# A change to a kernel

A Trainium2 kernel in Tile for eight cores. Each change is traced through the code before it is run; then its result is given, and at the end why.

## The reference

~~~python
import jax, jax.numpy as jnp
from jax import lax
import numpy as np
D_MODEL = 1024
BATCH = 1
SEQ = 512
DEPTH = 1
HEAD_DIM = 64
N_HEADS_SB = 8
N_HEADS_FOX = 8
D_SB = N_HEADS_SB * HEAD_DIM
D_FOX = N_HEADS_FOX * HEAD_DIM
D_MIX = D_SB + D_FOX
D_IN = 3 * D_SB + 3 * D_FOX + N_HEADS_FOX
D_FF = 2816
D_PLE = 256
BLOCK_Q = 128
EPS = 1e-6
FFN_RES_WEIGHT = 0.5
FORGET_BIAS_INIT = 3.0
kernel_name = "hybrid_stickbreak_fox_macaron_block"
def rms_norm(x, g):
    xf = x.astype(jnp.float32)
    y = xf * lax.rsqrt(jnp.mean(xf * xf, axis=-1, keepdims=True) + EPS)
    return (y * g.astype(jnp.float32)).astype(x.dtype)
def swiglu(h, w_gate, w_up, w_down):
    return (jax.nn.silu(h @ w_gate) * (h @ w_up)) @ w_down
def split_heads(t, n_heads):
    b, s, _ = t.shape
    return t.reshape(b, s, n_heads, HEAD_DIM).transpose(0, 2, 1, 3)
def merge_heads(t):
    b, h, s, d = t.shape
    return t.transpose(0, 2, 1, 3).reshape(b, s, h * d)
def stick_breaking_block(q_blk, k_pre, v_pre, q_start):
    n_q = q_blk.shape[2]
    n_k = k_pre.shape[2]
    z = jnp.einsum('bhqd,bhkd->bhqk', q_blk.astype(jnp.float32), k_pre.astype(jnp.float32)) * (HEAD_DIM ** -0.5)
    t_idx = q_start + jnp.arange(n_q)[:, None]
    s_idx = jnp.arange(n_k)[None, :]
    causal = s_idx < t_idx
    log_1m_beta = jnp.where(causal, jax.nn.log_sigmoid(-z), 0.0)
    tail = lax.cumsum(log_1m_beta, axis=3, reverse=True) - log_1m_beta
    a = jnp.where(causal, jnp.exp(jax.nn.log_sigmoid(z) + tail), 0.0)
    return jnp.einsum('bhqk,bhkd->bhqd', a, v_pre.astype(jnp.float32))
def forgetting_block(q_blk, k_pre, v_pre, fcum_q, fcum_k, q_start):
    n_q = q_blk.shape[2]
    n_k = k_pre.shape[2]
    logits = jnp.einsum('bhqd,bhkd->bhqk', q_blk.astype(jnp.float32), k_pre.astype(jnp.float32)) * (HEAD_DIM ** -0.5)
    logits = logits + fcum_q[..., :, None] - fcum_k[..., None, :]
    t_idx = q_start + jnp.arange(n_q)[:, None]
    s_idx = jnp.arange(n_k)[None, :]
    logits = jnp.where(s_idx <= t_idx, logits, -jnp.inf)
    w = jax.nn.softmax(logits, axis=-1)
    return jnp.einsum('bhqk,bhkd->bhqd', w, v_pre.astype(jnp.float32))
def token_mixer(h, w_in, b_forget, sb_group_g, fox_group_g, w_out):
    b, s, _ = h.shape
    proj = h @ w_in
    o = np.cumsum([0, D_SB, D_SB, D_SB, D_FOX, D_FOX, D_FOX, N_HEADS_FOX])
    q_sb = split_heads(proj[..., o[0]:o[1]], N_HEADS_SB)
    k_sb = split_heads(proj[..., o[1]:o[2]], N_HEADS_SB)
    v_sb = split_heads(proj[..., o[2]:o[3]], N_HEADS_SB)
    q_fx = split_heads(proj[..., o[3]:o[4]], N_HEADS_FOX)
    k_fx = split_heads(proj[..., o[4]:o[5]], N_HEADS_FOX)
    v_fx = split_heads(proj[..., o[5]:o[6]], N_HEADS_FOX)
    f_logit = proj[..., o[6]:o[7]].astype(jnp.float32) + b_forget.astype(jnp.float32)
    fcum = lax.cumsum(jax.nn.log_sigmoid(f_logit), axis=1).transpose(0, 2, 1)
    outs_sb, outs_fx = [], []
    for i in range(s // BLOCK_Q):
        s0 = i * BLOCK_Q
        s1 = s0 + BLOCK_Q
        outs_sb.append(stick_breaking_block(q_sb[:, :, s0:s1], k_sb[:, :, :s1], v_sb[:, :, :s1], s0))
        outs_fx.append(forgetting_block(q_fx[:, :, s0:s1], k_fx[:, :, :s1], v_fx[:, :, :s1],
                                        fcum[:, :, s0:s1], fcum[:, :, :s1], s0))
    o_sb = merge_heads(jnp.concatenate(outs_sb, axis=2))
    o_fx = merge_heads(jnp.concatenate(outs_fx, axis=2))
    merged = jnp.concatenate([rms_norm(o_sb, sb_group_g), rms_norm(o_fx, fox_group_g)], axis=-1)
    return merged.astype(h.dtype) @ w_out
def setup_float32(seed: int = 0) -> dict:
    key = jax.random.key(0)
    ks = iter(jax.random.split(key, 32))
    def dense(shape, fan_in):
        return jax.random.normal(next(ks), (DEPTH,) + shape, jnp.float32) * (fan_in ** -0.5)
    def gain(dim):
        return 1.0 + 0.02 * jax.random.normal(next(ks), (DEPTH, dim), jnp.float32)
    inp = {}
    inp["x"] = jax.random.normal(next(ks), (BATCH, SEQ, D_MODEL), jnp.float32)
    inp["p"] = jax.random.normal(next(ks), (DEPTH, BATCH, SEQ, D_PLE), jnp.float32)
    inp["ffn1_pre_g"] = gain(D_MODEL)
    inp["ffn1_w_gate"] = dense((D_MODEL, D_FF), D_MODEL)
    inp["ffn1_w_up"] = dense((D_MODEL, D_FF), D_MODEL)
    inp["ffn1_w_down"] = dense((D_FF, D_MODEL), D_FF)
    inp["ffn1_post_g"] = gain(D_MODEL)
    inp["mix_pre_g"] = gain(D_MODEL)
    inp["w_in"] = dense((D_MODEL, D_IN), D_MODEL)
    inp["b_forget"] = FORGET_BIAS_INIT + 0.5 * jax.random.normal(next(ks), (DEPTH, N_HEADS_FOX), jnp.float32)
    inp["sb_group_g"] = gain(D_SB)
    inp["fox_group_g"] = gain(D_FOX)
    inp["w_out"] = dense((D_MIX, D_MODEL), D_MIX)
    inp["mix_post_g"] = gain(D_MODEL)
    inp["ffn2_pre_g"] = gain(D_MODEL)
    inp["ffn2_w_gate"] = dense((D_MODEL, D_FF), D_MODEL)
    inp["ffn2_w_up"] = dense((D_MODEL, D_FF), D_MODEL)
    inp["ffn2_w_down"] = dense((D_FF, D_MODEL), D_FF)
    inp["ffn2_post_g"] = gain(D_MODEL)
    inp["ple_pre_g"] = gain(D_MODEL)
    inp["w_ple_gate"] = dense((D_MODEL, D_MODEL), D_MODEL)
    inp["w_ple_proj"] = dense((D_PLE, D_MODEL), D_PLE)
    inp["ple_post_g"] = gain(D_MODEL)
    return inp
def reference_float32(x, p, ffn1_pre_g, ffn1_w_gate, ffn1_w_up, ffn1_w_down, ffn1_post_g,
              mix_pre_g, w_in, b_forget, sb_group_g, fox_group_g, w_out, mix_post_g,
              ffn2_pre_g, ffn2_w_gate, ffn2_w_up, ffn2_w_down, ffn2_post_g,
              ple_pre_g, w_ple_gate, w_ple_proj, ple_post_g):
    for i in range(DEPTH):
        f1 = swiglu(rms_norm(x, ffn1_pre_g[i]), ffn1_w_gate[i], ffn1_w_up[i], ffn1_w_down[i])
        x = x + FFN_RES_WEIGHT * rms_norm(f1, ffn1_post_g[i])
        m = token_mixer(rms_norm(x, mix_pre_g[i]), w_in[i], b_forget[i],
                        sb_group_g[i], fox_group_g[i], w_out[i])
        x = x + rms_norm(m, mix_post_g[i])
        f2 = swiglu(rms_norm(x, ffn2_pre_g[i]), ffn2_w_gate[i], ffn2_w_up[i], ffn2_w_down[i])
        x = x + FFN_RES_WEIGHT * rms_norm(f2, ffn2_post_g[i])
        gate = jax.nn.sigmoid(rms_norm(x, ple_pre_g[i]) @ w_ple_gate[i])
        e = gate * (p[i] @ w_ple_proj[i])
        x = x + rms_norm(e, ple_post_g[i])
    return x
_drawn_inputs = setup_float32
def setup_float32(seed=0):
    import zlib
    import numpy as np
    out = dict(_drawn_inputs(seed))
    spreads = {}
    factors = {'ffn1_pre_g': 3.938,
     'ffn1_post_g': 5.565,
     'mix_pre_g': 3.333,
     'sb_group_g': 23.919,
     'fox_group_g': 24.442,
     'mix_post_g': 12.32,
     'ffn2_pre_g': 24.019,
     'ffn2_post_g': 37.685,
     'ple_pre_g': 33.9,
     'ple_post_g': 24.111}
    for name, (base, spread) in spreads.items():
        noise = np.random.default_rng([zlib.crc32(name.encode()), seed]).standard_normal(out[name].shape)
        drawn = base * np.exp(spread * noise) if base else spread * noise
        out[name] = __import__('jax').numpy.asarray(drawn.astype(out[name].dtype))
    for name, factor in factors.items():
        out[name] = (out[name] * factor).astype(out[name].dtype)
    return out
def setup_inputs():
    return {k: jnp.asarray(v).astype(jnp.bfloat16) for k, v in setup_float32(0).items()}
def reference(**inputs):
    out = reference_float32(**{k: v.astype(jnp.float32) for k, v in inputs.items()})
    return jax.tree.map(lambda v: v.astype(jnp.bfloat16), out)
~~~

## The kernel

This version passes the check below. Parts that the changes do not touch are left out, as marked.

~~~python
import concourse.bass as bass
from concourse import mybir
from concourse.libnrt import PhysicalAddress, get_dma_mask_from_physical, logical_to_physical_core_id
AF = mybir.ActivationFunctionType
ALU = mybir.AluOpType
BF = mybir.dt.bfloat16
F16 = mybir.dt.float16
F32 = mybir.dt.float32
EPS = 1e-6
ACT_SCALE = 2.0 ** -6
NEG = -1.0e30
AGC = ((0, 1), (1, 4), (4, 8))
RSC = ((0, 2), (2, 5), (5, 7), (7, 8))
LN_SET = "natural_log_exp_and_others"
def input_shard_spec():
    a = ("core_a", "core_b", "hbm")
    spec = {
        "p": (None, None, a, None),
        "b_forget": (None, a),
    }
    for n in ("ffn1", "ffn2"):
        spec[n + "_w_gate"] = (None, None, a)
        spec[n + "_w_up"] = (None, None, a)
        spec[n + "_w_down"] = (None, a, None)
    return spec
class Kernel:
    def __init__(self, tc, ins, outs, pool, pp):
        self.tc, self.nc, self.ins, self.out = tc, tc.nc, ins, outs[0]
        self.pool, self.pp = pool, pp
        self.n = 0
    def sb(self, shape, dt, name, tag=None):
        return self.pool.tile(shape, dt, name=name, tag=tag or name)
    def after(self, later, earlier):
        self.tc.add_manual_dep(
            later.ins,
            earlier.ins.name,
            mybir.DependencyInfo(mybir.DependencyClass.Sync, mybir.DependencyReason.DATA),
            reason="load order",
        )
    def mm(self, out, lhsT, rhs, start, stop, share=False):
        return self.nc.tensor.matmul(out, lhsT, rhs, start=start, stop=stop, skip_group_check=share)
    def buffers(self):
        sb = self.sb
        self.B = [self.pp.tile([128, 512], F32, name=f"bank{i}") for i in range(8)]
        self.rs = {}
        self.ag = {}
        for n in (1, 2):
            self.rs[n] = [sb([128, 8, b - a, 64], F16, f"rsin{n}_{a}") for a, b in RSC]
            self.ag[n] = [sb([128, b - a, 8, 64], F16, f"agin{n}_{a}") for a, b in AGC]
        self.oin = sb([128, 8, 64], F16, "oin")
        self.fin = sb([128, 8, 512], BF, "fin")
    def shared(self):
        t = self.rs[1] + self.ag[1] + [self.oin] + self.ag[2] + self.rs[2] + [self.fin]
        return [x[:] for x in t]
    def consts(self):
        nc, sb = self.nc, self.sb
        g = nc.gpsimd
        self.identb = sb([128, 128], BF, "identb")
        self.ident = sb([128, 128], F16, "ident")
        self.onesb = sb([128, 128], BF, "onesb")
        self.blkb = sb([128, 128], BF, "blkb")
        self.eps = sb([128, 1], F32, "eps")
        self.epss = sb([128, 1], F32, "epss")
        self.un = sb([128, 128], F16, "un")
        self.negones = sb([128, 128], F16, "negones")
        self.masksb = sb([128, 128], BF, "masksb")
        self.maskfx = sb([128, 128], BF, "maskfx")
        self.tri = sb([128, 512], BF, "tri")
        self.pair = sb([128, 128], F32, "pair")
        self.one32 = sb([1, 1], F32, "one32")
        nc.vector.memset(self.one32[:], 1.0)
        v = nc.vector
        v.memset(self.eps[:], EPS)
        v.memset(self.epss[:], EPS * ACT_SCALE * ACT_SCALE)
        self.wrm = sb([128, 512], BF, "wrm")
        self.twosb = sb([128, 128], BF, "twosb")
        v.memset(self.onesb[:], 1.0)
        v.memset(self.wrm[:], 0.0)
        v.memset(self.ident[:], 1.0)
        v.memset(self.twosb[:], 2.0)
        def sel(t, base, mult, step, op, fill, n=128):
            g.affine_select(out=t, in_=t, pattern=[[step, n]], compare_op=op, fill=fill, base=base, channel_multiplier=mult)
        sel(self.ident[:], 0, 1, -1, ALU.is_equal, 0.0)
        v.tensor_copy(self.identb[:], self.ident[:])
    def consts_late(self):
        nc = self.nc
        g, v = nc.gpsimd, nc.vector
        def sel(t, base, mult, step, op, fill, n=128):
            g.affine_select(out=t, in_=t, pattern=[[step, n]], compare_op=op, fill=fill, base=base, channel_multiplier=mult)
        g.memset(self.un[:], -1.0)
        sel(self.un[:], 0, 1, -1, ALU.is_ge, 0.0)
# ... lines 92 to 95 left out
        sel(self.maskfx[:], 0, 1, -1, ALU.is_ge, NEG)
        g.memset(self.tri[:], 1.0)
        sel(self.tri[:], 0, -1, 1, ALU.is_ge, 0.0, 512)
        g.memset(self.blkb[:], 0.0)
        g.memset(self.blkb[0:64, 0:64], 1.0)
        g.memset(self.blkb[64:128, 64:128], 1.0)
        g.memset(self.fin[:], 0.0)
        g.memset(self.pair[:], 0.0)
        for b in (-64, 0, 64):
            sel(self.pair[:], b, 1, -1, ALU.not_equal, 1.0 / 1024)
    def load_first(self):
        nc, sb, ins = self.nc, self.sb, self.ins
        x = ins["x"]
        self.x = [sb([128, 1024], BF, f"x{i}", f"early{i}") for i in range(4)]
        self.gpre = sb([8, 128], BF, "gpre")
        self.wg, self.wu, self.wd = {}, {}, {}
        def ldx(i, h=None, eng=None):
            c = slice(0, 1024) if h is None else slice(h * 512, h * 512 + 512)
            (eng or nc.sync).dma_start(out=self.x[i][:, c], in_=x[0, i * 128:(i + 1) * 128, c])
        ldx(0, 0)
# ... lines 116 to 124 left out
    def alloc_ffn(self, n):
        self.wg[n] = [self.sb([128, 2, 352], BF, f"wg{n}_{j}", f"wg{j}") for j in range(4)]
        self.wu[n] = [self.sb([128, 2, 352], BF, f"wu{n}_{j}", f"wu{j}") for j in range(4)]
        self.wd[n] = self.sb([128, 3, 1024], BF, f"wd{n}", "wd")
    def load_gu(self, n, j):
        nc = self.nc
        r = slice(j * 256, (j + 1) * 256)
        a = nc.sync.dma_start(out=self.wg[n][j][:], in_=self.ins[f"ffn{n}_w_gate"][0, r, :].rearrange("(k p) f -> p k f", p=128))
        nc.sync.dma_start(out=self.wu[n][j][:], in_=self.ins[f"ffn{n}_w_up"][0, r, :].rearrange("(k p) f -> p k f", p=128))
        return a
    def load_down(self, n):
        nc = self.nc
        w = self.ins[f"ffn{n}_w_down"]
        a = nc.sync.dma_start(out=self.wd[n][:, 0:2, :], in_=w[0, 0:256, :].rearrange("(k p) f -> p k f", p=128))
        nc.sync.dma_start(out=self.wd[n][0:96, 2, :], in_=w[0, 256:352, :])
        return a
    def load_small(self):
        nc, sb, ins = self.nc, self.sb, self.ins
# ... lines 143 to 151 left out
        self.pid = nc.sync.partition_id()
        nc.sync.dma_start(out=self.xo[:], in_=ins["x"][0, bass.ds(self.pid * 64, 64), :])
    def load_win(self):
        nc, sb, ins = self.nc, self.sb, self.ins
        self.wq = sb([128, 8, 384], BF, "wq")
        self.wf = sb([128, 8, 1], BF, "wf")
        w = ins["w_in"]
        for s, b in enumerate((0, 3, 1, 4, 2, 5)):
            nc.sync.dma_start(
                out=self.wq[:, :, s * 64:(s + 1) * 64],
                in_=w[0, :, bass.ds(self.pid * 64 + b * 512, 64)].rearrange("(k p) f -> p k f", p=128),
            )
        nc.sync.dma_start(out=self.wf[:], in_=w[0, :, bass.ds(self.pid + 3072, 1)].rearrange("(k p) f -> p k f", p=128))
    def load_wout(self, gate):
        nc = self.nc
        self.wo = self.sb([128, 8, 1024], BF, "wo")
        w = self.ins["w_out"]
        for h in range(2):
            for s in range(0, 8, 4):
                r = slice(h * 512 + s * 64, h * 512 + (s + 4) * 64)
                d = nc.sync.dma_start(
                    out=self.wo[h * 64:(h + 1) * 64, s:s + 4, :], in_=w[0, r, :].rearrange("(s p) n -> p s n", p=64)
                )
                if h == 0 and s == 0:
                    self.after(d, gate)
    def load_ple(self, gate):
        nc, sb, ins = self.nc, self.sb, self.ins
# ... lines 179 to 189 left out
    def load_pleg(self):
        nc, sb, ins = self.nc, self.sb, self.ins
        self.wpg = [sb([128, 1024], BF, f"wpg{k}", f"early{k}") for k in range(8)]
        for k in range(8):
            nc.sync.dma_start(out=self.wpg[k][:], in_=ins["w_ple_gate"][0, k * 128:(k + 1) * 128, :])
    def rstd(self, out, ss, scale, eps):
        nc = self.nc
        self.n += 1
        t = self.sb([128, ss.shape[1]], F32, f"ln{self.n}")
        nc.scalar.activation(t[:], ss, AF.Ln, bias=eps[:, 0:1], scale=scale)
        return nc.scalar.activation(out, t[:], AF.Exp, scale=-0.5)
    def warm(self, n, bank, cols=512):
        for _ in range(n):
            self.mm(self.B[bank][:, 0:cols], self.onesb[:], self.wrm[:, 0:cols], True, True)
    def prenorm_x(self):
        nc, B = self.nc, self.B
        self.hT = [self.sb([128, 8, 256], F16, f"hT{h}") for h in range(2)]
        self.gp = self.sb([128, 8], F32, "gp")
        self.xst = {}
        self.dg = [self.sb([128, 128], F16, f"dgx{i}") for i in range(4)]
# ... lines 210 to 232 left out
    def trans_x(self, half, kp, bank):
        st = self.B[bank]
        for i in range(2):
            for kk in range(2):
                k, c = kp * 2 + kk, kk * 256 + i * 128
                t = half * 2 + i
                self.mm(st[:, c:c + 128], self.x[t][:, k * 128:(k + 1) * 128], self.dg[t][:], True, True)
    def evac_x(self, half, kp, bank, eng):
        nc, st = self.nc, self.B[bank]
# ... lines 242 to 252 left out
    MS = ((0, 128), (128, 128), (256, 96))
    def gu(self, n, half, ks, rhs, ms=(0, 1, 2)):
        c = slice(half * 256, half * 256 + 256) if half is not None else slice(0, 512)
        for k in ks:
            for m in ms:
                o, w = self.MS[m]
                for t, bank in ((self.wg, m), (self.wu, 3 + m)):
                    self.mm(
                        self.B[bank][:w, c], t[n][k // 2][:, k % 2, o:o + w], rhs(k),
                        (k == 0) and half in (None, 0), k == 7, share=True,
                    )
    def silu(self, n, m):
        nc, B = self.nc, self.B
        o, w = self.MS[m]
        s = self.sb([128, 512], F16, f"silu{n}_{m}", f"silu{m}")
        nc.scalar.activation(s[:w, :], B[m][:w, :], AF.Silu)
        nc.vector.scalar_tensor_tensor(
            out=self.act[n][m][:w, :], in0=B[3 + m][:w, :], scalar=ACT_SCALE, in1=s[:w, :], op0=ALU.mult, op1=ALU.mult
        )
    DB = (6, 7, 0, 3, 1, 4, 2, 5)
    def down(self, n, cc, sem0):
        nc, B = self.nc, self.B
        def step(d, m):
            o, w = self.MS[m]
            self.mm(B[self.DB[d]][:], self.wd[n][:w, m, d * 128:(d + 1) * 128], self.act[n][m][:w, :], m == 0, m == 2)
        for d in range(6):
            for m in range(2):
                step(d, m)
        sd, c = None, 0
        for d in range(8):
            for m in range(2 if d < 6 else 0, 3):
                step(d, m)
            a, b = RSC[c]
            if d == a:
                sd = self.sb([128, 8, b - a, 64], F16, f"rsout{n}_{c}", f"rsout{c}")
            src = B[self.DB[d]][:].rearrange("p (s t) -> p s t", s=8)
            if d % 2 == 1:
                nc.scalar.copy(sd[:, :, d - a, :], src)
            else:
                nc.vector.tensor_copy(sd[:, :, d - a, :], src)
            if d == b - 1:
                k = cc.remote_dma_broadcast_einops(
                    self.rs[n][c][:], sd[:], remote_sem=cc.sems[sem0 + c], rearrange="R p S d t -> S p R d t"
                )
                cc.wait_inc(cc.sems[sem0 + c], k, acquire=[self.rs[n][c][:]])
                c += 1
    def chain_begin(self, tag, sf, st, gpost, gpp, gsq, xy):
        sb = self.sb
        return dict(
            tag=tag, sf=sf, st=st, gpost=gpost, gpp=gpp, gsq=gsq, xy=xy, first=True,
            u=sb([128, 8, 64], F16, f"u{tag}"),
            ug=sb([128, 8, 64], F16, f"ug{tag}"),
            sq=sb([128, 8, 64], BF, f"sq{tag}"),
            xu=sb([128, 8, 64], BF, f"xu{tag}"),
        )
    def chain_chunk(self, ch, f, k0, k1):
        nc = self.nc
        k = slice(k0, k1)
        n = k1 - k0
        f = f.rearrange("p (k t) -> p k t", k=n)
        def g(t):
            return t[:, k].unsqueeze(2).to_broadcast([128, n, 64])
        nc.scalar.activation(ch["sq"][:, k, :], f, AF.Square)
        nc.vector.tensor_mul(ch["xu"][:, k, :], f, ch["xy"][:, k, :])
        nc.vector.tensor_mul(ch["ug"][:, k, :], f, g(ch["gpp"]))
        for kk in range(k0, k1):
            nc.scalar.activation(ch["u"][:, kk, :], f[:, kk - k0, :], AF.Copy, scale=ch["gpost"][:, kk:kk + 1])
    def sums_f(self, ch, k0, k1):
        for kk in range(k0, k1):
            self.mm(ch["sf"][:, 0:64], self.onesb[:], ch["sq"][:, kk, :], kk == 0, kk == 7)
    def sums_s(self, ch, k0, k1):
        st = ch["st"]
        for kk in range(k0, k1):
            self.mm(st[:, 64:128], ch["gsq"][:, kk:kk + 1].to_broadcast([128, 128]), ch["sq"][:, kk, :], kk == 0, kk == 7, share=True)
        for kk in range(k0, k1):
            self.mm(st[:, 128:192], self.twosb[:], ch["xu"][:, kk, :], False, kk == 7, share=True)
    def chain_end(self, ch, eps, xg, s0, send):
        nc, sb, tag, st = self.nc, self.sb, ch["tag"], ch["st"]
        v = nc.vector
        r = sb([128, 64], F16, f"r{tag}")
        self.rstd(r[:], ch["sf"][:, 0:64], 1.0 / 1024, eps)
        q = [sb([128, 64], F32, f"q{tag}{i}") for i in range(4)]
        w = sb([128, 8, 64], F16, f"w{tag}")
        def wr(a, b):
            v.tensor_mul(w[:, a:b, :], ch["ug"][:, a:b, :], r[:].unsqueeze(1).to_broadcast([128, b - a, 64]))
        v.tensor_mul(q[0][:], st[:, 64:128], r[:])
        wr(0, 1)
        v.tensor_add(q[1][:], q[0][:], st[:, 128:192])
        wr(1, 2)
        v.tensor_mul(q[2][:], q[1][:], r[:])
        wr(2, 4)
        v.tensor_add(q[3][:], q[2][:], s0[:])
        r1 = sb([128, 64], F16, f"rn{tag}")
        self.rstd(r1[:], q[3][:], 1.0 / 1024, self.eps)
        wr(4, 8)
        v.tensor_add(w[:, 0:4, :], w[:, 0:4, :], xg[:, 0:4, :])
        v.tensor_add(w[:, 4:8, :], w[:, 4:8, :], xg[:, 4:8, :])
        h = sb([128, 8, 64], F16, f"h{tag}")
        for i, (a, b) in enumerate(AGC):
            v.tensor_mul(h[:, a:b, :], w[:, a:b, :], r1[:].unsqueeze(1).to_broadcast([128, b - a, 64]))
            send(i, h[:, a:b, :])
        return r, q[3]
    def chain_x(self, ch, r, x):
        nc, sb, tag = self.nc, self.sb, ch["tag"]
        v = nc.vector
        t = sb([128, 8, 64], F16, f"t{tag}")
        xn = sb([128, 8, 64], F32, f"x{tag}")
        v.tensor_mul(t[:], ch["u"][:], r[:].unsqueeze(1).to_broadcast([128, 8, 64]))
        v.tensor_add(xn[:], t[:], x[:])
        return xn
    def times(self, name, x, g, scale=1.0):
        t = self.sb([128, 8, 64], F16, name)
        self.nc.vector.scalar_tensor_tensor(
            out=t[:], in0=x[:], scalar=scale, in1=g.unsqueeze(2).to_broadcast([128, 8, 64]), op0=ALU.mult, op1=ALU.mult
        )
        return t
    def gate_mm(self, out, src, ks):
        for k in ks:
            for h in range(2):
                self.mm(
                    out[h * 64:(h + 1) * 64, :], src[:, k, :], self.wpg[k][:, h * 512:(h + 1) * 512], k == 0, k == 7, share=True
                )
    def back(self, src, dst):
        for k in range(8):
            h = k // 4
            self.mm(dst[h * 64:(h + 1) * 64, (k % 4) * 128:(k % 4 + 1) * 128], src[:, k, :], self.ident[:], True, True)
    def reduce_rs(self, n, c, bank):
        a, b = RSC[c]
        w = (b - a) * 64
        for R in range(8):
            self.mm(self.B[bank][:, 0:w], self.ident[:], self.rs[n][c][:, R, :, :], R == 0, R == 7)
        return self.B[bank][:, 0:w]
    def gather(self, cc, n, i, src, sem):
        k = cc.remote_dma_broadcast_einops(self.ag[n][i][:], src, remote_sem=cc.sems[sem], repeat="R p k t -> S p k R t")
        cc.wait_inc(cc.sems[sem], k, acquire=[self.ag[n][i][:]])
    def hk(self, n, k):
        for i, (a, b) in enumerate(AGC):
            if a <= k < b:
                return self.ag[n][i][:, k - a, :, :].rearrange("p r t -> p (r t)")
    def qkv(self):
        nc, B, sb = self.nc, self.B, self.sb
        def qk(k):
            h = self.hk(1, k)
            self.mm(B[0][:], self.wq[:, k, 0:128], h, k == 0, k == 7)
            self.mm(B[1][:], self.wq[:, k, 128:256], h, k == 0, k == 7)
        def vf(k):
            h = self.hk(1, k)
            for i in range(4):
                bank, o = B[2 + i // 2], (i % 2) * 129
                first = k == 0 and i % 2 == 0
                self.mm(bank[:, o:o + 128], h[:, i * 128:(i + 1) * 128], self.wq[:, k, 256:384], first, k == 7, share=True)
                self.mm(bank[:, o + 128:o + 129], h[:, i * 128:(i + 1) * 128], self.wf[:, k, :], False, k == 7, share=True)
        for k in range(4):
            qk(k)
            vf(k)
        for k in range(4, 8):
            qk(k)
        for k in range(4, 8):
            vf(k)
        self.q = sb([128, 512], F16, "q")
        self.k = sb([128, 512], F16, "k")
        self.v = sb([128, 4, 128], F16, "v")
        nc.scalar.mul(self.q[:], B[0][:], 0.125)
        nc.vector.tensor_copy(self.k[:], B[1][:])
        spf = sb([128, 4], F32, "spf")
        for i in range(2):
            fv = B[2 + i][:, 0:258].rearrange("p (i c) -> p i c", i=2)
            nc.scalar.activation(spf[:, 2 * i:2 * i + 2], fv[:, :, 128], AF.Softplus, bias=self.negb[:], scale=-1.0)
        fhi = sb([128, 4], BF, "fhi")
        flo = sb([128, 4], BF, "flo")
        nc.vector.tensor_copy(fhi[:], spf[:])
        nc.vector.tensor_sub(flo[:], spf[:], fhi[:])
        self.fhl = (fhi, flo)
        for i in range(2):
            fv = B[2 + i][:, 0:258].rearrange("p (i c) -> p i c", i=2)
            nc.vector.tensor_copy(self.v[:, 2 * i:2 * i + 2, :], fv[:, :, 0:128])
    def attention(self):
        nc, B, sb = self.nc, self.B, self.sb
# ... lines 431 to 439 left out
        L = [B[2][:, 256:384], B[2][:, 0:256], B[1][:, 0:384], B[0][:, 0:512]]
# ... lines 441 to 444 left out
        def logits(i):
            self.mm(L[i], q[64:128, i * 128:(i + 1) * 128], k[64:128, 0:(i + 1) * 128], i != 0, False, share=True)
            self.mm(L[i][:, i * 128:(i + 1) * 128], self.identb[:], self.maskfx[:], False, True, share=True)
        def un(j):
            for jj in range(3, j, -1):
                self.mm(z[j][:, (jj - j) * 128:], self.negones[:], sp[jj][:], False, False, share=True)
            self.mm(z[j], self.un[:], sp[j][:], False, True, share=True)
# ... lines 452 to 454 left out
        for i in (2, 1, 0):
            logits(i)
        nl, nm, P, ssum = [None] * 4, [None] * 4, [None] * 4, [None] * 4
        for i in (3, 2, 1, 0):
            w = (i + 1) * 128
            nl[i] = sb([128, w], F32, f"nl{i}")
            nm[i] = sb([128, 1], F32, f"nm{i}")
            nc.vector.tensor_tensor_reduce(
                out=nl[i][:], in0=L[i], in1=cb[:, 0:w], scale=-1.0, scalar=3.0e38, op0=ALU.add, op1=ALU.min, accum_out=nm[i][:]
            )
        for j in (1, 0):
            un(j)
        dg = {}
        a = [sb([128, 512 - j * 128], F16, f"a{j}") for j in range(4)]
        def aexp(j):
            nc.scalar.activation(a[j][:], z[j], AF.Exp)
        aexp(3)
        aexp(2)
        for i in (3, 2, 1, 0):
            w = (i + 1) * 128
            P[i] = sb([128, w], F16, f"P{i}")
            ssum[i] = sb([128, 1], F32, f"ssum{i}")
            nc.scalar.activation(P[i][:], nl[i][:], AF.Exp, bias=nm[i][:], scale=-1.0, accum_out=ssum[i][:])
        aexp(1)
        aexp(0)
        osb, ofx = B[3][0:64, :], B[7][64:128, :]
        so = sb([128, 8, 64], F16, "so")
        PT = sb([128, 4, 512], F16, "PT")
        def norm(i):
            rc = sb([128, 1], F32, f"rc{i}")
            dg[i] = sb([128, 128], F16, f"dg{i}")
            nc.vector.reciprocal(rc[:], ssum[i][:])
            nc.vector.tensor_scalar_mul(dg[i][:], self.ident[:], rc[:])
            for j in range(i + 1):
                self.mm(L[i][:, j * 128:(j + 1) * 128], P[i][:, j * 128:(j + 1) * 128], dg[i][:], True, True)
        def back(i, eng):
            src = L[i].rearrange("p (j c) -> p j c", c=128)
            dst = PT[:, 0:i + 1, i * 128:(i + 1) * 128]
            if eng is nc.scalar:
                nc.scalar.copy(dst, src)
            else:
                nc.vector.tensor_copy(dst, src)
        def pv(i):
            for j in range(i + 1):
                self.mm(ofx[:, i * 128:(i + 1) * 128], v[:, j, 64:128], PT[:, j, i * 128:(i + 1) * 128], j == 0, j == i)
        norm(3)
        norm(2)
        back(3, nc.vector)
        norm(1)
        back(2, nc.vector)
        norm(0)
        pv(3)
        back(1, nc.scalar)
        back(0, nc.vector)
        pv(2)
        for j in range(4):
            self.mm(osb[:, j * 128:512], v[:, j, 0:64], a[j][:], j == 0, j == 3)
        nc.scalar.copy(so[0:64].rearrange("p s t -> p (s t)"), osb)
        pv(1)
        pv(0)
        nc.vector.tensor_copy(so[64:128].rearrange("p s t -> p (s t)"), ofx)
        return so
    def group_norm(self):
        nc, B, sb = self.nc, self.B, self.sb
        ss = B[7][:, 0:64]
        sq = sb([128, 8, 64], BF, "sqo")
        w = sb([128, 8, 64], F16, "wo_")
        nc.scalar.activation(sq[:, 0:4, :], self.oin[:, 0:4, :], AF.Square)
        nc.vector.tensor_mul(sq[:, 4:8, :], self.oin[:, 4:8, :], self.oin[:, 4:8, :])
        for kk in range(8):
            self.mm(ss, self.blkb[:], sq[:, kk, :], kk == 0, kk == 7)
        nc.vector.tensor_mul(w[:], self.oin[:], self.gg.unsqueeze(2).to_broadcast([128, 8, 64]))
        r = sb([128, 64], F16, "ro")
        self.rstd(r[:], ss, 1.0 / 512, self.eps)
        mg = sb([128, 8, 64], F16, "mg")
        for h in range(2):
            k = slice(h * 4, h * 4 + 4)
            nc.vector.tensor_mul(mg[:, k, :], w[:, k, :], r[:].unsqueeze(1).to_broadcast([128, 4, 64]))
        self.mg = mg
    def mix_out(self, c, bank):
        m = self.B[bank][:, 0:128]
        for dd in range(2):
            d = c * 2 + dd
            for s in range(8):
                self.mm(
                    m[:, dd * 64:dd * 64 + 64], self.wo[:, s, d * 128:(d + 1) * 128], self.mg[:, s, :],
                    s == 0 and dd == 0, s == 7, share=True,
                )
        return m
    def run(self, cc):
        nc, B, sb = self.nc, self.B, self.sb
        A, V = nc.scalar, nc.vector
# ... lines 547 to 572 left out
        def hA(k):
            return self.hT[0][:, k, :]
        def hB(k):
            return self.hT[1][:, k, :]
# ... lines 577 to 592 left out
        g1post, gmpre, gmpost, g2pre, g2post, gppre = (gt[:, i * 8:(i + 1) * 8] for i in range(6))
        for t in (g1post, g2post):
            V.tensor_scalar_mul(t, t, 0.5)
        gpp = [sb([128, 8], F32, f"gpp{i}") for i in range(3)]
        for t, a, b, f in zip(gpp, (g1post, gmpost, g2post), (gmpre, g2pre, gppre), (1.0, 1.0, 0.5)):
            V.scalar_tensor_tensor(out=t[:], in0=a, scalar=f, in1=b, op0=ALU.mult, op1=ALU.mult)
        gph = sb([128, 8], F32, "gph")
# ... lines 600 to 611 left out
        xg = sb([128, 8, 64], F16, "xg0")
        V.tensor_mul(xg[:], xT[:], gmpre.unsqueeze(2).to_broadcast([128, 8, 64]))
        xy = sb([128, 8, 64], F16, "xy0")
        V.tensor_mul(xy[:], xT[:], g1post.unsqueeze(2).to_broadcast([128, 8, 64]))
        self.gu(1, 1, (3,), hB)
        self.gu(1, 1, (4, 5, 6, 7), hB, (0,))
# ... lines 618 to 626 left out
        nc.scalar.preload_act_table_set(LN_SET)
        self.down(1, cc, 0)
        redb = (6, 0, 1, 7)
        ch = self.chain_begin("f1", B[2], B[3], g1post, gpp[0], gs[:, 0:8], xy)
        for c in range(4):
            f = self.reduce_rs(1, c, redb[c])
            self.chain_chunk(ch, f, *RSC[c])
            if c == 1:
                self.sums_f(ch, *RSC[0])
                self.sums_s(ch, *RSC[0])
        self.sums_f(ch, 2, 8)
        self.sums_s(ch, 2, 8)
        self.warm(14, 4)
        r, s0 = self.chain_end(ch, self.epss, xg, s0, lambda i, h: self.gather(cc, 1, i, h, 4 + i))
        gate = nc.scalar.preload_act_table(AF.Softplus)
        x1 = self.chain_x(ch, r, xT)
        x16 = sb([128, 8, 64], F16, "x16")
        nc.scalar.copy(x16[:], x1[:])
        xg = self.times("xg1", x1, g2pre)
        xy = self.times("xy1", x1, gmpost)
        xgp = self.times("xgp", x1, gppre, 0.5)
        self.qkv()
        self.alloc_ffn(2)
        self.load_wout(gate)
        self.load_ple(gate)
        for j in range(4):
            self.load_gu(2, j)
        self.load_down(2)
        so = self.attention()
        k = cc.remote_dma_broadcast_einops(self.oin[:], so[:], remote_sem=cc.sems[7], rearrange="R p S t -> S p R t")
        cc.wait_inc(cc.sems[7], k, acquire=[self.oin[:]])
        pT = sb([128, 2, 64], BF, "pT")
        for j in range(2):
            self.mm(B[1][:, j * 64:(j + 1) * 64], self.prow[:, j * 128:(j + 1) * 128], self.identb[0:64, 0:64], True, True)
        V.tensor_copy(pT[:], B[1][:, 0:128].rearrange("p (j t) -> p j t", j=2))
        self.gate_mm(B[6], xgp, range(8))
        pas = sb([128, 512], F32, "pas", "junk1")
        x2T = sb([128, 512], F32, "x2T", "junk0")
        ppg = sb([128, 512], F32, "ppg")
        self.group_norm()
        A.copy(pas[:], B[6][:])
        for j in range(2):
            for h in range(2):
                self.mm(B[0][h * 64:(h + 1) * 64, :], pT[:, j, :], self.wpp[:, j, h * 512:(h + 1) * 512], j == 0, j == 1, share=True)
        self.back(x16, B[1])
        V.tensor_scalar_mul(ppg[:], B[0][:], 0.5)
        A.copy(x2T[:], B[1][:])
        ch = self.chain_begin("m2", B[0], B[1], gmpost, gpp[1], gs[:, 16:24], xy)
        mb = (4, 5, 2, 3)
        for c in range(4):
            m = self.mix_out(c, mb[c])
            self.chain_chunk(ch, m, c * 2, c * 2 + 2)
        ugp = sb([128, 8, 64], F16, "ugp")
        for k in range(8):
            A.activation(ugp[:, k, :], ch["u"][:, k, :], AF.Copy, scale=gph[:, k:k + 1])
        self.sums_f(ch, 0, 8)
        self.sums_s(ch, 0, 8)
        self.gate_mm(B[6], ugp, range(8))
        self.back(ch["u"], B[7])
        self.warm(2, 2)
        r, s2 = self.chain_end(ch, self.eps, xg, s0, lambda i, h: self.gather(cc, 2, i, h, 8 + i))
        for h in range(2):
            self.mm(B[2][h * 64:(h + 1) * 64, 0:1], r[0:1, :], self.ident[0:1, 0:1], h == 0, True, share=True)
            self.mm(B[2][h * 64:(h + 1) * 64, 1:2], s2[0:1, :], self.one32[0:1, 0:1], False, True, share=True)
        rs2 = sb([128, 2], F32, "rs2T")
        A.copy(rs2[:], B[2][:, 0:2])
        nc.scalar.preload_act_table(AF.Silu)
        x2 = self.chain_x(ch, r, x1)
        xy = self.times("xy2", x2, g2post)
        V.scalar_tensor_tensor(out=pas[:], in0=B[6][:], scalar=rs2[:, 0:1], in1=pas[:], op0=ALU.mult, op1=ALU.add)
        V.scalar_tensor_tensor(out=x2T[:], in0=B[7][:], scalar=rs2[:, 0:1], in1=x2T[:], op0=ALU.mult, op1=ALU.add)
        s2T = sb([128, 1], F32, "s2T")
        V.tensor_scalar(out=s2T[:], in0=rs2[:, 1:2], scalar1=1.0 / 1024, scalar2=EPS, op0=ALU.mult, op1=ALU.add)
        def h2(k):
            return self.hk(2, k)
        self.gu(2, None, (0, 1, 2, 3), h2)
        for m in range(3):
            self.gu(2, None, (4, 5, 6, 7), h2, (m,))
            self.silu(2, m)
        nc.scalar.preload_act_table_set("exp_and_others")
        self.down(2, cc, 11)
        pb, ut, st, s1p = B[3], B[5], B[1], B[7]
        st2 = sb([128, 8, 2], BF, "st2")
        V.memset(st2[:], 1.0 / 1024)
        V.tensor_scalar_mul(st2[:, :, 1], gs[:, 32:40], 1.0 / 1024)
        two = sb([128, 1], BF, "two")
        V.memset(two[:], 2.0 / 1024)
        mhalf = sb([128, 1], F32, "mhalf")
        V.memset(mhalf[:], -0.5)
        def rpow(out, ms):
            nc.gpsimd.tensor_tensor(out=out, in0=ms, in1=mhalf[:], op=ALU.pow)
        ch = self.chain_begin("f3", None, None, g2post, gpp[2], None, xy)
        redb = (6, 0, 4, 2)
        def sums(a, b):
            for k in range(a, b):
                for h in range(2):
                    o = st[h * 64:(h + 1) * 64]
                    self.mm(o[:, 0:2], ch["sq"][:, k, :], st2[:, k, :], k == 0, k == 7, share=True)
            for k in range(a, b):
                for h in range(2):
                    o = s1p[h * 64:(h + 1) * 64]
                    self.mm(o[:, 0:1], ch["xu"][:, k, :], two[:], k == 0, k == 7, share=True)
        for c in range(4):
            f = self.reduce_rs(2, c, redb[c])
            self.chain_chunk(ch, f, *RSC[c])
            if c == 1:
                sums(0, 2)
                self.gate_mm(pb, ch["ug"], range(0, 2))
        sums(2, 8)
        self.gate_mm(pb, ch["ug"], range(2, 8))
        self.back(ch["u"], ut)
        sc = sb([128, 3], F32, "scp")
        V.tensor_scalar_add(sc[:, 0:1], st[:, 0:1], EPS * ACT_SCALE * ACT_SCALE)
        V.tensor_copy(sc[:, 1:2], st[:, 1:2])
        V.tensor_copy(sc[:, 2:3], s1p[:, 0:1])
        r = sb([128, 1], F32, "rf3")
        rpow(r[:], sc[:, 0:1])
        q = [sb([128, 1], F32, f"qp{i}") for i in range(2)]
        V.scalar_tensor_tensor(out=q[0][:], in0=sc[:, 1:2], scalar=r[:], in1=sc[:, 2:3], op0=ALU.mult, op1=ALU.add)
        V.scalar_tensor_tensor(out=q[1][:], in0=q[0][:], scalar=r[:], in1=s2T[:], op0=ALU.mult, op1=ALU.add)
        r3 = sb([128, 1], F32, "r3p")
        rpow(r3[:], q[1][:])
        ty = sb([128, 2, 512], F32, "ty", "hT0")
        xe = sb([128, 2, 512], F32, "xe", "hT1")
        t, y, x3, e = ty[:, 0, :], ty[:, 1, :], xe[:, 0, :], xe[:, 1, :]
        H = [slice(h * 256, h * 256 + 256) for h in range(2)]
        for c in H:
            V.scalar_tensor_tensor(out=t[:, c], in0=pb[:, c], scalar=r[:], in1=pas[:, c], op0=ALU.mult, op1=ALU.add)
            nc.scalar.activation(y[:, c], t[:, c], AF.Tanh, scale=r3[:])
        ej = sb([128, 512], F32, "ej", "junk1")
        e2 = sb([128, 512], BF, "e2")
        es = sb([128, 2], F32, "es2")
        for h, c in enumerate(H):
            V.scalar_tensor_tensor(out=e[:, c], in0=y[:, c], scalar=1.0, in1=ppg[:, c], op0=ALU.add, op1=ALU.mult)
            nc.scalar.activation(e2[:, c], e[:, c], AF.Square, accum_out=es[:, h:h + 1])
        V.scalar_tensor_tensor(out=x3, in0=ut[:], scalar=r[:], in1=x2T[:], op0=ALU.mult, op1=ALU.add)
        V.tensor_mul(ej[:], e, self.gpo[:])
        for h in range(2):
            self.mm(B[0][:, 0:1], self.pair[:], es[:, h:h + 1], h == 0, h == 1)
        em = sb([128, 1], F32, "em")
        V.tensor_scalar_add(em[:], B[0][:, 0:1], EPS)
        re = sb([128, 1], F32, "re")
        rpow(re[:], em[:])
        fo = sb([128, 512], BF, "fo")
        for c in H:
            V.scalar_tensor_tensor(out=fo[:, c], in0=ej[:, c], scalar=re[:], in1=x3[:, c], op0=ALU.mult, op1=ALU.add)
        self.collect(cc, fo, H)
    def collect(self, cc, fo, H):
        nc, tc = self.nc, self.tc
        for i, c in enumerate(H):
            sem = cc.sems[15 + i]
            for arm in tc.SwitchCoreId([mybir.EngineType.Pool], n=512):
                rank = arm.logical % 8
                base = arm.logical - rank
                phys = [logical_to_physical_core_id(base + q, arm.node_id_4, trn_type="TRN2") for q in range(8)]
                dst = PhysicalAddress.from_phys(phys[0], node_id=arm.node_id_4)
                cc.remote_dma(
                    self.fin[:, rank, c], fo[:, c], remote_sem=sem, pid=dst.pnc, routing_id=dst.rid,
                    dma_engine_mask=get_dma_mask_from_physical(phys[rank], phys[0]),
                )
                if rank == 0:
                    total = sum(bin(get_dma_mask_from_physical(p, phys[0])).count("1") for p in phys)
                    cc.wait_inc(sem, total, acquire=[self.fin[:]])
        for c in H:
            for h, eng in ((0, nc.sync), (1, nc.scalar)):
                eng.dma_start(
                    out=self.out[0, :, h * 512 + c.start:h * 512 + c.stop].rearrange("(r t) c -> t r c", t=64),
                    in_=self.fin[h * 64:(h + 1) * 64, :, c],
                )
def kernel(tc, ins, outs):
    with tc.sbuf_pool(name="sb", bufs=1) as pool, tc.psum_pool(name="ps", bufs=1) as pp:
        k = Kernel(tc, ins, outs, pool, pp)
        k.buffers()
        with tc.manual_schedule():
            with tc.collective(replica_groups=[list(range(8))], shared_outs=k.shared(), sems=17) as cc:
                k.run(cc)
~~~

## The check

Each version is built for the chip and then run in the instruction-level simulator with its race detector on. The run must end, and the outputs must be finite and agree with the reference within bounds. A version can fail by a data race, a semaphore race, a deadlock, NaN or inf, wrong values, a read of memory that it has not written, or a refusal by the build. The simulator fills memory that was never written with NaN and refuses most reads of bytes that still belong to an earlier tile. Tile gives a tile its slot at its first write; tiles of one tag take their slots in the order in which the code first writes them, while other ready work may be reordered; a deadlock over slots is found when the kernel is built. The race detector takes semaphore waits and drains, with what follows from them, as order. Queue order serves between TensorE's matmuls and transposes, except in the row-tile case below; on another engine it does not order a compute instruction's write after an earlier compute instruction's read, whatever the distance. It also counts as data races, when nothing orders them, two engines on one PSUM bank and 32-partition quadrant, reads included; two matmuls from different row tiles of one tiling mode into one bank and quadrant; and two Pool instructions in which different Q7 cores both read or both write the same 16 partitions, the cores being counted from each operand's start partition. A wait on an engine's compute instruction covers its earlier compute instructions. Most reads of SBUF or PSUM bytes last written under another tensor's name are refused, padding included.

## Change 1, to the kernel above

~~~diff
--- before.py
+++ after.py
@@ -48,9 +48,9 @@
             self.rs[n] = [sb([128, 8, b - a, 64], F16, f"rsin{n}_{a}") for a, b in RSC]
             self.ag[n] = [sb([128, b - a, 8, 64], F16, f"agin{n}_{a}") for a, b in AGC]
         self.oin = sb([128, 8, 64], F16, "oin")
-        self.fin = sb([128, 8, 512], BF, "fin")
+        self.fin = [sb([128, 8, 256], BF, f"fin{i}") for i in range(2)]
     def shared(self):
-        t = self.rs[1] + self.ag[1] + [self.oin] + self.ag[2] + self.rs[2] + [self.fin]
+        t = self.rs[1] + self.ag[1] + [self.oin] + self.ag[2] + self.rs[2] + self.fin
         return [x[:] for x in t]
     def consts(self):
         nc, sb = self.nc, self.sb
@@ -99,7 +99,8 @@
         g.memset(self.blkb[:], 0.0)
         g.memset(self.blkb[0:64, 0:64], 1.0)
         g.memset(self.blkb[64:128, 64:128], 1.0)
-        g.memset(self.fin[:], 0.0)
+        for t in self.fin:
+            g.memset(t[:], 0.0)
         g.memset(self.pair[:], 0.0)
         for b in (-64, 0, 64):
             sel(self.pair[:], b, 1, -1, ALU.not_equal, 1.0 / 1024)
@@ -298,25 +299,29 @@
                 c += 1
     def chain_begin(self, tag, sf, st, gpost, gpp, gsq, xy):
         sb = self.sb
-        return dict(
-            tag=tag, sf=sf, st=st, gpost=gpost, gpp=gpp, gsq=gsq, xy=xy, first=True,
+        ch = dict(
+            tag=tag, sf=sf, st=st, gpost=gpost, gpp=gpp, gsq=gsq, xy=xy,
             u=sb([128, 8, 64], F16, f"u{tag}"),
-            ug=sb([128, 8, 64], F16, f"ug{tag}"),
             sq=sb([128, 8, 64], BF, f"sq{tag}"),
             xu=sb([128, 8, 64], BF, f"xu{tag}"),
         )
+        if gpp is not None:
+            ch["ug"] = sb([128, 8, 64], F16, f"ug{tag}")
+        return ch
+    def scaled(self, out, f, g, k0, k1):
+        n = k1 - k0
+        k = slice(k0, k1)
+        self.nc.vector.tensor_mul(out[:, k, :], f.rearrange("p (k t) -> p k t", k=n), g[:, k].unsqueeze(2).to_broadcast([128, n, 64]))
     def chain_chunk(self, ch, f, k0, k1):
         nc = self.nc
         k = slice(k0, k1)
-        n = k1 - k0
-        f = f.rearrange("p (k t) -> p k t", k=n)
-        def g(t):
-            return t[:, k].unsqueeze(2).to_broadcast([128, n, 64])
-        nc.scalar.activation(ch["sq"][:, k, :], f, AF.Square)
-        nc.vector.tensor_mul(ch["xu"][:, k, :], f, ch["xy"][:, k, :])
-        nc.vector.tensor_mul(ch["ug"][:, k, :], f, g(ch["gpp"]))
-        for kk in range(k0, k1):
-            nc.scalar.activation(ch["u"][:, kk, :], f[:, kk - k0, :], AF.Copy, scale=ch["gpost"][:, kk:kk + 1])
+        fk = f.rearrange("p (k t) -> p k t", k=k1 - k0)
+        nc.scalar.activation(ch["sq"][:, k, :], fk, AF.Square)
+        if ch["gpp"] is None:
+            self.scaled(ch["u"], f, ch["gpost"], k0, k1)
+        nc.vector.tensor_mul(ch["xu"][:, k, :], fk, ch["xy"][:, k, :])
+        if ch["gpp"] is not None:
+            self.scaled(ch["ug"], f, ch["gpp"], k0, k1)
     def sums_f(self, ch, k0, k1):
         for kk in range(k0, k1):
             self.mm(ch["sf"][:, 0:64], self.onesb[:], ch["sq"][:, kk, :], kk == 0, kk == 7)
@@ -366,11 +371,15 @@
             out=t[:], in0=x[:], scalar=scale, in1=g.unsqueeze(2).to_broadcast([128, 8, 64]), op0=ALU.mult, op1=ALU.mult
         )
         return t
+    def scale_pleg(self, g):
+        self.wpgs = [t[:].bitcast(F16) for t in self.wpg]
+        for k in range(8):
+            self.nc.vector.tensor_scalar_mul(self.wpgs[k], self.wpg[k][:], g[:, k:k + 1])
     def gate_mm(self, out, src, ks):
         for k in ks:
             for h in range(2):
                 self.mm(
-                    out[h * 64:(h + 1) * 64, :], src[:, k, :], self.wpg[k][:, h * 512:(h + 1) * 512], k == 0, k == 7, share=True
+                    out[h * 64:(h + 1) * 64, :], src[:, k, :], self.wpgs[k][:, h * 512:(h + 1) * 512], k == 0, k == 7, share=True
                 )
     def back(self, src, dst):
         for k in range(8):
@@ -477,6 +486,7 @@
             nc.scalar.activation(P[i][:], nl[i][:], AF.Exp, bias=nm[i][:], scale=-1.0, accum_out=ssum[i][:])
         aexp(1)
         aexp(0)
+        T = [B[0][:, 0:128], *L[1:]]
         osb, ofx = B[3][0:64, :], B[7][64:128, :]
         so = sb([128, 8, 64], F16, "so")
         PT = sb([128, 4, 512], F16, "PT")
@@ -486,9 +496,9 @@
             nc.vector.reciprocal(rc[:], ssum[i][:])
             nc.vector.tensor_scalar_mul(dg[i][:], self.ident[:], rc[:])
             for j in range(i + 1):
-                self.mm(L[i][:, j * 128:(j + 1) * 128], P[i][:, j * 128:(j + 1) * 128], dg[i][:], True, True)
+                self.mm(T[i][:, j * 128:(j + 1) * 128], P[i][:, j * 128:(j + 1) * 128], dg[i][:], True, True)
         def back(i, eng):
-            src = L[i].rearrange("p (j c) -> p j c", c=128)
+            src = T[i].rearrange("p (j c) -> p j c", c=128)
             dst = PT[:, 0:i + 1, i * 128:(i + 1) * 128]
             if eng is nc.scalar:
                 nc.scalar.copy(dst, src)
@@ -499,17 +509,17 @@
                 self.mm(ofx[:, i * 128:(i + 1) * 128], v[:, j, 64:128], PT[:, j, i * 128:(i + 1) * 128], j == 0, j == i)
         norm(3)
         norm(2)
+        norm(1)
         back(3, nc.vector)
-        norm(1)
+        norm(0)
         back(2, nc.vector)
-        norm(0)
-        pv(3)
         back(1, nc.scalar)
         back(0, nc.vector)
+        pv(3)
+        for j in (3, 2, 1, 0):
+            self.mm(osb[:, j * 128:512], v[:, j, 0:64], a[j][:], j == 3, j == 0, share=True)
+        nc.scalar.copy(so[0:64].rearrange("p s t -> p (s t)"), osb)
         pv(2)
-        for j in range(4):
-            self.mm(osb[:, j * 128:512], v[:, j, 0:64], a[j][:], j == 0, j == 3)
-        nc.scalar.copy(so[0:64].rearrange("p s t -> p (s t)"), osb)
         pv(1)
         pv(0)
         nc.vector.tensor_copy(so[64:128].rearrange("p s t -> p (s t)"), ofx)
@@ -636,6 +646,8 @@
                 self.sums_s(ch, *RSC[0])
         self.sums_f(ch, 2, 8)
         self.sums_s(ch, 2, 8)
+        for c in range(4):
+            self.scaled(ch["u"], B[redb[c]][:, 0:(RSC[c][1] - RSC[c][0]) * 64], g1post, *RSC[c])
         self.warm(14, 4)
         r, s0 = self.chain_end(ch, self.epss, xg, s0, lambda i, h: self.gather(cc, 1, i, h, 4 + i))
         gate = nc.scalar.preload_act_table(AF.Softplus)
@@ -644,7 +656,7 @@
         nc.scalar.copy(x16[:], x1[:])
         xg = self.times("xg1", x1, g2pre)
         xy = self.times("xy1", x1, gmpost)
-        xgp = self.times("xgp", x1, gppre, 0.5)
+        self.scale_pleg(gph)
         self.qkv()
         self.alloc_ffn(2)
         self.load_wout(gate)
@@ -659,7 +671,7 @@
         for j in range(2):
             self.mm(B[1][:, j * 64:(j + 1) * 64], self.prow[:, j * 128:(j + 1) * 128], self.identb[0:64, 0:64], True, True)
         V.tensor_copy(pT[:], B[1][:, 0:128].rearrange("p (j t) -> p j t", j=2))
-        self.gate_mm(B[6], xgp, range(8))
+        self.gate_mm(B[6], x16, range(8))
         pas = sb([128, 512], F32, "pas", "junk1")
         x2T = sb([128, 512], F32, "x2T", "junk0")
         ppg = sb([128, 512], F32, "ppg")
@@ -669,24 +681,22 @@
             for h in range(2):
                 self.mm(B[0][h * 64:(h + 1) * 64, :], pT[:, j, :], self.wpp[:, j, h * 512:(h + 1) * 512], j == 0, j == 1, share=True)
         self.back(x16, B[1])
-        V.tensor_scalar_mul(ppg[:], B[0][:], 0.5)
+        A.mul(ppg[:], B[0][:], 0.5)
         A.copy(x2T[:], B[1][:])
         ch = self.chain_begin("m2", B[0], B[1], gmpost, gpp[1], gs[:, 16:24], xy)
         mb = (4, 5, 2, 3)
         for c in range(4):
             m = self.mix_out(c, mb[c])
             self.chain_chunk(ch, m, c * 2, c * 2 + 2)
-        ugp = sb([128, 8, 64], F16, "ugp")
-        for k in range(8):
-            A.activation(ugp[:, k, :], ch["u"][:, k, :], AF.Copy, scale=gph[:, k:k + 1])
         self.sums_f(ch, 0, 8)
         self.sums_s(ch, 0, 8)
-        self.gate_mm(B[6], ugp, range(8))
+        for c in range(4):
+            self.scaled(ch["u"], B[mb[c]][:, 0:128], gmpost, c * 2, c * 2 + 2)
         self.back(ch["u"], B[7])
-        self.warm(2, 2)
+        self.gate_mm(B[6], ch["u"], range(8))
         r, s2 = self.chain_end(ch, self.eps, xg, s0, lambda i, h: self.gather(cc, 2, i, h, 8 + i))
         for h in range(2):
-            self.mm(B[2][h * 64:(h + 1) * 64, 0:1], r[0:1, :], self.ident[0:1, 0:1], h == 0, True, share=True)
+            self.mm(B[2][h * 64:(h + 1) * 64, 0:1], r[0:1, :], self.ident[0:1, 0:1], True, True, share=True)
             self.mm(B[2][h * 64:(h + 1) * 64, 1:2], s2[0:1, :], self.one32[0:1, 0:1], False, True, share=True)
         rs2 = sb([128, 2], F32, "rs2T")
         A.copy(rs2[:], B[2][:, 0:2])
@@ -715,7 +725,7 @@
         V.memset(mhalf[:], -0.5)
         def rpow(out, ms):
             nc.gpsimd.tensor_tensor(out=out, in0=ms, in1=mhalf[:], op=ALU.pow)
-        ch = self.chain_begin("f3", None, None, g2post, gpp[2], None, xy)
+        ch = self.chain_begin("f3", None, None, g2post, None, None, xy)
         redb = (6, 0, 4, 2)
         def sums(a, b):
             for k in range(a, b):
@@ -731,9 +741,11 @@
             self.chain_chunk(ch, f, *RSC[c])
             if c == 1:
                 sums(0, 2)
-                self.gate_mm(pb, ch["ug"], range(0, 2))
+            if c == 2:
+                self.gate_mm(pb, ch["u"], range(0, 2))
+        self.gate_mm(pb, ch["u"], range(2, 5))
         sums(2, 8)
-        self.gate_mm(pb, ch["ug"], range(2, 8))
+        self.gate_mm(pb, ch["u"], range(5, 8))
         self.back(ch["u"], ut)
         sc = sb([128, 3], F32, "scp")
         V.tensor_scalar_add(sc[:, 0:1], st[:, 0:1], EPS * ACT_SCALE * ACT_SCALE)
@@ -756,10 +768,13 @@
         ej = sb([128, 512], F32, "ej", "junk1")
         e2 = sb([128, 512], BF, "e2")
         es = sb([128, 2], F32, "es2")
+        def x3_half(c):
+            V.scalar_tensor_tensor(out=x3[:, c], in0=ut[:, c], scalar=r[:], in1=x2T[:, c], op0=ALU.mult, op1=ALU.add)
+        x3_half(H[0])
         for h, c in enumerate(H):
             V.scalar_tensor_tensor(out=e[:, c], in0=y[:, c], scalar=1.0, in1=ppg[:, c], op0=ALU.add, op1=ALU.mult)
             nc.scalar.activation(e2[:, c], e[:, c], AF.Square, accum_out=es[:, h:h + 1])
-        V.scalar_tensor_tensor(out=x3, in0=ut[:], scalar=r[:], in1=x2T[:], op0=ALU.mult, op1=ALU.add)
+        x3_half(H[1])
         V.tensor_mul(ej[:], e, self.gpo[:])
         for h in range(2):
             self.mm(B[0][:, 0:1], self.pair[:], es[:, h:h + 1], h == 0, h == 1)
@@ -773,25 +788,23 @@
         self.collect(cc, fo, H)
     def collect(self, cc, fo, H):
         nc, tc = self.nc, self.tc
-        for i, c in enumerate(H):
-            sem = cc.sems[15 + i]
-            for arm in tc.SwitchCoreId([mybir.EngineType.Pool], n=512):
-                rank = arm.logical % 8
-                base = arm.logical - rank
-                phys = [logical_to_physical_core_id(base + q, arm.node_id_4, trn_type="TRN2") for q in range(8)]
-                dst = PhysicalAddress.from_phys(phys[0], node_id=arm.node_id_4)
-                cc.remote_dma(
-                    self.fin[:, rank, c], fo[:, c], remote_sem=sem, pid=dst.pnc, routing_id=dst.rid,
-                    dma_engine_mask=get_dma_mask_from_physical(phys[rank], phys[0]),
-                )
-                if rank == 0:
-                    total = sum(bin(get_dma_mask_from_physical(p, phys[0])).count("1") for p in phys)
-                    cc.wait_inc(sem, total, acquire=[self.fin[:]])
-        for c in H:
+        sems = cc.sems[15:17]
+        for arm in tc.SwitchCoreId([mybir.EngineType.Pool], n=512):
+            rank = arm.logical % 8
+            base = arm.logical - rank
+            phys = [logical_to_physical_core_id(base + q, arm.node_id_4, trn_type="TRN2") for q in range(8)]
+            masks = [get_dma_mask_from_physical(p, phys[0]) for p in phys]
+            dst = PhysicalAddress.from_phys(phys[0], node_id=arm.node_id_4)
+            for t, c, sem in zip(self.fin, H, sems):
+                cc.remote_dma(t[:, rank, :], fo[:, c], remote_sem=sem, pid=dst.pnc, routing_id=dst.rid, dma_engine_mask=masks[rank])
+            if rank == 0:
+                for t, sem in zip(self.fin, sems):
+                    cc.wait_inc(sem, sum(bin(m).count("1") for m in masks), acquire=[t[:]])
+        for t, c in zip(self.fin, H):
             for h, eng in ((0, nc.sync), (1, nc.scalar)):
                 eng.dma_start(
                     out=self.out[0, :, h * 512 + c.start:h * 512 + c.stop].rearrange("(r t) c -> t r c", t=64),
-                    in_=self.fin[h * 64:(h + 1) * 64, :, c],
+                    in_=t[h * 64:(h + 1) * 64],
                 )
 def kernel(tc, ins, outs):
     with tc.sbuf_pool(name="sb", bufs=1) as pool, tc.psum_pool(name="ps", bufs=1) as pp:
~~~

### Trace

1. Hunks in diff order.
- `buffers`/`shared`/`consts_late`: `fin` [128,8,512] becomes two [128,8,256] tiles, each memset on Pool.
- `chain_begin`: `first` goes; `ug` exists only with a `gpp`.
- `scaled`, `chain_chunk`: the ACT Copy loop for `u` goes. `u` is written by VectorE, in the chunk when `gpp` is None and later otherwise.
- `scale_pleg`, `gate_mm`: `wpg` is rewritten in place as F16 and read as `wpgs`.
- `attention`: `T[0]` moves to `B[0][:, 0:128]`; `norm`, `back` and `pv` are reordered; the `osb` loop runs 3..0.
- `run`, f1 part: `u` from banks 6, 0, 1, 7 after the sums; `xgp` replaced by `scale_pleg(gph)` and `x16`.
- `run`, m2 part: `ppg` on ACT; `ugp` dropped; `u` from banks 4, 5, 2, 3; `warm(2, 2)` dropped; rs2 matmuls both start.
- `run`, f3 part: `gpp` None; `gate_mm` split 0-2, 2-5, 5-8; `x3` by halves.
- `collect`: one switch, two sends, two waits.

2. `fin`. Per-partition bytes are 8·512·2 = 8192 before and 2·8·256·2 = 8192 after. Each tile is fully memset before use. `fo[:, c]` is [128,256] and `t[:, rank, :]` is [128,256]. The output read `t[h * 64:(h + 1) * 64]` is [64,8,256], matching `"(r t) c -> t r c"`. On ranks other than 0 the read meets the memset bytes under the same tile name. Space falls elsewhere too, since `xgp`, `ugp` and one `ug` are gone.

3. Could a semaphore in `collect` receive the wrong count? `sems = cc.sems[15:17]` are numbers 15 and 16 of 17. Every rank sends half 0 on 15 and half 1 on 16, with `masks[rank]`. Rank 0 waits on each for the sum of bits over all eight masks, as the old `total` did. The two streams use separate semaphores, so half 1 cannot fill half 0's count. Rank 0 issues both of its own sends before either wait, so neither wait blocks a send. Each wait acquires its own tile.

4. Who still reads `ug`? `chain_end` does, for f1 and m2, where `gpp[0]` and `gpp[1]` are passed. f3 never calls `chain_end`, and its `gate_mm` calls now take `u`. No printed line reads `ch["first"]`.

5. f1's late `u`: are the banks still holding the reduced sums? `reduce_rs` uses `redb = (6, 0, 1, 7)`, four distinct banks. Between chunk and read, PE writes only B[2] (`sf`) and B[3] (`st`). Trip c=0 reads `B[6][:, 0:128]` into k 0..1, c=1 reads `B[0][:, 0:192]` into 2..4, c=3 reads `B[7][:, 0:64]` into 7. `warm(14, 4)` touches bank 4. The next writer of B[0] and B[1] is `qkv`, later in program order, and Tile orders it after these reads. `chain_x` reads `u` after all four. Each `tensor_mul` has one PSUM input, which the Trainium skill's PSUM page allows VectorE.

6. `scale_pleg`: `self.wpgs[k]` is `wpg[k][:].bitcast(F16)`, and input and output are the same bytes at the same element width, in place. Could the split-half VectorE mode spoil it? The Trainium skill's VectorE page warns of partial overlap, where one port overwrites source elements the other has not read yet. Here the shift is zero, so every element is read at its own address before that address is written. The scalar is a [128,1] F32 column. `wpg` is DMA-written by `load_pleg`; its call is on no printed line of `run`, so its place is in a left-out part, and the gate order inside `load_ple` is also left out. Every printed `gate_mm` follows `scale_pleg`, and a raw `wpg` has no remaining printed reader.

7. Are the scales equal? Before: `xgp` = x1·gppre·0.5, `ugp` = u·`gph`, and f3's `ug` = f·`gpp[2]` with `gpp[2]` = 0.5·g2post·gppre. The three products feed one sum, `pb`·r + `pas` with `pas` = B[6]·r + `pas`, so in the passing code `gph` must be 0.5·gppre. Now the factor sits in `wpgs`, and the left operands are `x16`, `u` (f·gmpost) and `u` (f·g2post). All three match. The write of `gph` is left out between its creation and the printed f1 code. The weights are about 1/32·17, well inside F16.

8. Attention aliasing: `T[0]` lies inside `T[3]`, which is `B[0][:, 0:512]`. Is `T[3]` read before it is overwritten? The order is norm(3), norm(2), norm(1), `back(3, nc.vector)`, norm(0), back(2), back(1), back(0). back(3) copies all of B[0] into `PT[:, 0:4, 384:512]` before norm(0)'s matmul writes B[0][:, 0:128]; this is a tracked write after read. VectorE issues back(3) and then norm(0)'s `reciprocal`, while PE waits for both, so there is no cycle. norm(1) writes `B[2][:, 0:256]`, whose logits, and L[0] beside them, were consumed into `nl` before any `P`. back(0) reads `T[0]` after norm(0). Each PT slice consumed by `pv` is written: pv(3) uses back(3) and pv(0) uses back(0).

9. `osb` reversed, in B[3] partitions 0..63. j=3: start clears the bits of bank 3 in quadrants 0 and 1, then writes 384:512. j=2 writes 256:512 without start: 256:384 has clear bits and is overwritten, 384:512 accumulates. j=1 adds 128:256 fresh. j=0 adds 0:128 fresh and stops over all 512 columns. The Trainium skill's PSUM page gives exactly this overwrite-or-add rule by column. `pv` writes bank 7, so nothing disturbs bank 3 between. The sum is that of the ascending loop. `share=True` skips the group check.

10. m2: banks 4, 5, 2, 3 are each read as `[:, 0:128]`, k two at a time, into `u`. `sums_f` and `sums_s` use B[0] and B[1], so the sources stand. `ppg` by `A.mul` reads B[0], and the `sf` matmul that follows waits for ACT. `back` writes B[7] and `gate_mm` writes B[6] after `pas` has copied the first product.

11. Removing `warm(2, 2)`: it had left zeros with set bits across bank 2, on which the old h=1 matmul without start relied. Now bank 2 holds mix_out data with bits set. With `True` on both, h=0 clears quadrants 0-1 and h=1 clears quadrants 2-3; then each column-1 matmul meets clear bits and overwrites. Had h=1 stayed False, it would have added onto stale sums; the `True, True` prevents it. The reads of B[2] by `scaled` precede these writes in tracked order.

12. f3: in `chain_chunk`, `u` is written before use: chunks (0,2), (2,5), (5,7), (7,8). `gate_mm(pb, ch["u"], range(0, 2))` runs at c=2, then 2..4, then 5..7, so k=0 starts and k=7 stops once per half. Bank 3 has no other user among redb (6,0,4,2), st 1, ut 5 and s1p 7.

13. Pool tags at the tail: `x3_half(H[0])` may now be the first write of `xe` (tag hT1), whose `hT` readers were PE matmuls of ffn1. `ej` (junk1) is first written after `pas` is read by the `t` loop, and `x2T` (junk0) is read under its own name. Halves 0:256 and 256:512 cover `x3` before `fo` reads it.

14. Weighing: no fault was met in the printed lines. The riskiest new access is norm(0) writing `B[0][:, 0:128]` over `T[3]`, closed by `back(3, nc.vector)` standing before `norm(0)`; next is the bank 2 restart, closed by `True, True`. The left-out `load_pleg` call and the slice of `cc.sems` carry the remaining doubt. The forecast is that the version passes.

Verdict before the run: it passes the check (chance of passing: 87 in 100).

### Result

The version passed the check.

## Why change 1 passed

A near version gave wrong values:

~~~text
AssertionError: relative error 1.488956e+02 > 2e-2
assert 148.89563887418632 < 0.02
~~~

From that version to this one:

~~~diff
--- before.py
+++ after.py
@@ -697,5 +697,5 @@
         r, s2 = self.chain_end(ch, self.eps, xg, s0, lambda i, h: self.gather(cc, 2, i, h, 8 + i))
         for h in range(2):
-            self.mm(B[2][h * 64:(h + 1) * 64, 0:1], r[0:1, :], self.ident[0:1, 0:1], h == 0, True, share=True)
+            self.mm(B[2][h * 64:(h + 1) * 64, 0:1], r[0:1, :], self.ident[0:1, 0:1], True, True, share=True)
             self.mm(B[2][h * 64:(h + 1) * 64, 1:2], s2[0:1, :], self.one32[0:1, 0:1], False, True, share=True)
         rs2 = sb([128, 2], F32, "rs2T")
~~~

The version holds, and the place where it could most easily have broken is the pair of rs2 matmuls into `B[2]`. The change removed `self.warm(2, 2)`. That call wrote `onesb` times the zero tile `wrm` over all 512 columns and 128 partitions, so a later matmul without start added onto zeros.

Without it, bank 2 holds the `mix_out` sums of c=2, from `mb = (4, 5, 2, 3)`, in columns 0 to 127, with their bits set. The deciding rule is on the Trainium skill's PSUM page: a starting matmul clears the bits of its bank only in the 32-partition quadrants it writes, and a matmul without start adds where the bit is set.

With `h == 0`, only quadrants 0 and 1 are cleared. For h=1 both columns add onto old sums, so `rs2[64:128]` is wrong. It multiplies the `B[6]` and `B[7]` sums that go into `pas` and `x2T`, and it sets `s2T`. These feed the output's columns 512 to 1023 directly, and the other columns through `es`, `self.pair` and `re`. That is the near version's finite error of 1.488956e+02; its message does not name the place, but only that line differs.

`True, True` makes h=1 clear quadrants 2 and 3. The `False` matmul into column 1 then meets clear bits and overwrites. The earlier `scaled` reads of bank 2 precede these writes. What a chip does is not run.

The trace in hindsight. The forecast was right. Step 11 decided it: it names the removed warm call, the stale `mix_out` sums and the line that closes them, which the near run confirms. Step 14 ranked this second, behind `norm(0)`.

Step 5 is false in "Between chunk and read, PE writes only B[2] (`sf`) and B[3] (`st`)": after the first chunk `reduce_rs` also writes B[0], B[1] and B[7]. The conclusion stands, because the four `redb` banks are distinct.

Step 3 gives a wrong reason in "Rank 0 issues both of its own sends before either wait, so neither wait blocks a send": `cc.wait_inc` here only declares the count and holds no engine, in either order. It is the later reads of each `fin` tile that wait. The conclusion stands.

The result settles the doubts over the slice `cc.sems[15:17]`, the `load_pleg` call and `gph`; the last two, in steps 6 and 7, rest partly on left-out lines. Step 13 also leans on unprinted lines, for the remaining `hT` readers.

To carry over. When a change removes a matmul that wrote zeros to a PSUM bank, check each later matmul into that bank without start, quadrant by quadrant, for what it now adds onto.
